# A change to a kernel

A Trainium2 kernel in raw Bass. Each change is traced through the code before it is run; then its result is given, and at the end why.

## The inputs

From the reference program:

~~~python
D_MODEL = 1024
BATCH = 1
SEQ = 512
DEPTH = 1
NSA_HEADS = 8
NSA_KV_GROUPS = 2
NSA_HEAD_DIM = 64
CMP_BLOCK = 32
CMP_STRIDE = 16
CMP_HIDDEN = 128
SEL_BLOCK = 64
SEL_TOPK = 8
WINDOW = 512
Q_BLOCK = 128
GLA_HEADS = 4
GLA_DK = 64
GLA_DV = 128
GLA_CHUNK = 64
GLA_LOWRANK = 16
GLA_TAU = 16.0
D_FF = 2816
EPS = 1e-6
NEG_INF = -1e30
FORCE = 1e9
NSA_Q_W = NSA_HEADS * NSA_HEAD_DIM
NSA_KV_W = NSA_KV_GROUPS * NSA_HEAD_DIM
GLA_K_W = GLA_HEADS * GLA_DK
GLA_V_W = GLA_HEADS * GLA_DV
D_MIX = NSA_Q_W + GLA_V_W
IN_SPLITS = (NSA_Q_W, NSA_KV_W, NSA_KV_W, NSA_KV_W, NSA_KV_W, NSA_KV_W, NSA_KV_W, NSA_HEADS * 3, GLA_K_W, GLA_K_W, GLA_V_W, GLA_V_W, GLA_LOWRANK)
D_IN_PROJ = sum(IN_SPLITS)
D_POOL = D_MODEL
POOL_GROUPS = 4
POOL_GROUP_DIM = D_POOL // POOL_GROUPS
POOL_WINDOWS = (2, 4, 8, 16)
D_MLSTM = D_MODEL
MLSTM_HEADS = 4
HEAD_DIM = D_MLSTM // MLSTM_HEADS
N_DIRS = 2
CONV_WIDTH = 5
CHUNK = 128
N_BRANCHES = 2
NEG_INIT = -1e30
_drawn_inputs = setup_inputs
def setup_inputs(seed=0):
    out = dict(first_inputs(seed))
    for name, value in second_inputs(seed + 1).items():
        if name != "x":
            out[name + "_2"] = value
    return out
def setup_inputs(seed=0):
    import zlib
    import numpy as np
    out = dict(_drawn_inputs(seed))
    spreads = {}
    factors = {'ffn1_norm': 3.915,
     'nsa_pe_k': 64.0,
     'nsa_pe_v': 32.961,
     'gla_norm': 21.793,
     'ffn2_norm': 5.996,
     'conv_qk_b_2': 8.0,
     'b_igate_2': 51.494,
     'nsa_w1_k': 5.354,
     'nsa_w2_k': 5.082}
    for name, (base, spread) in spreads.items():
        noise = np.random.default_rng([zlib.crc32(name.encode()), seed]).standard_normal(out[name].shape)
        drawn = base * np.exp(spread * noise) if base else spread * noise
        out[name] = __import__('jax').numpy.asarray(drawn.astype(out[name].dtype))
    for name, factor in factors.items():
        out[name] = (out[name] * factor).astype(out[name].dtype)
    return out
~~~

## The kernel

This version passes the check below. Parts that the changes do not touch are left out, as marked.

~~~python
from contextlib import ExitStack
import concourse.bass as bass
import numpy as np
from concourse import mybir
F32 = mybir.dt.float32
F32R = mybir.dt.float32r
I32 = mybir.dt.int32
ALU = mybir.AluOpType
ACT = mybir.ActivationFunctionType
AX = mybir.AxisListType
P = 128
T = 512
D = 1024
DC = D // P
TT = T // P
FF = 2816
FT = FF // P
EPS = 1e-6
NEG = -1e30
NH, NG, DH = 8, 2, 64
# ... lines 21 to 26 stand in the diff
NCH = T // MC
VW = MD + 1
Y_FREE = 2
# ... lines 30 to 34 left out
def kept(t):
    return t if t < MT_Q else t - HPG
RING = 3
POOL_ADDS = 6
PV_BANK = 4
# ... lines 40 to 58 left out
U_PA = U_MIX2 + 2
U_OUT = U_PA + 2 * DC
NUNITS = U_OUT + DC
# ... lines 62 to 68 stand in the diff
CONST_COLS = _at
FIRST_CONST = CONSTS["dist"][0]
PARAMS = {}
_at = 0
for _name, _width in (("g_ffn1", DC), ("g_mix", DC), ("g_ffn2", DC), ("g_final", DC), ("g_pre", DC),
                      ("g_post", DC), ("b_a", 2), ("g_gla", 1), ("pool_scale", DC), ("conv_w", 16 * CONV),
                      ("conv_b", 16), ("g_mlstm", DC), ("b_merge", 2 * DC), ("b_if", 1), ("pe", 32),
                      ("w2", 2 * DH), ("w_a2", GH * GDK)):
# ... lines 77 to 79 left out
class Chain:
    def __init__(self, engine, sem):
        self.engine, self.sem, self.n, self.offset = engine, sem, 0, 0
# ... lines 83 to 86 left out
    def enter(self, i, per):
        self.offset, self.per, self.first = i * per, per, self.n
    def leave(self, count):
        assert self.n - self.first == self.per, (self.n - self.first, self.per)
        self.n, self.offset = self.first + count * self.per, 0
def build(nc, dram, out):
    with ExitStack() as ctx:
        def sb(name, shape, dt=F32, scope=ctx):
            return scope.enter_context(nc.sbuf_tensor(name, shape, dt))
        def sem(name):
            return ctx.enter_context(nc.semaphore(name))
        ps = ctx.enter_context(nc.psum_tensor("ps", [P, 8, T], F32))
# ... lines 99 to 104 left out
        scr = sb("scr", [P, DC, T])
# ... lines 106 to 113 left out
        def c_(name):
            at, width = CONSTS[name]
            return const[:, at:at + width]
        def p_(name, a=0, b=None):
            at, width = PARAMS[name]
            return param[:, at + a:at + (width if b is None else b)]
        ident, ones = c_("ident"), c_("ones")
        g_both, g_square = both_col[:, 0:DC], both_col[:, DC:2 * DC]
        def weight(name, c):
            return g_both[:, c:c + 1] if name == "both" else p_(name, c, c + 1)
# ... lines 124 to 129 left out
        mixer = ExitStack()
        own = ExitStack()
        queries = sb("queries", [P, HPG, T], F32, own)
# ... lines 133 to 145 stand in the diff
        prob_t = sb("prob_t", [P, 4, T], F32, mixer)
        bias = sb("bias", [P, NG, T], F32, mixer)
        beyond = sb("beyond", [P, 2, T], F32, mixer)
# ... lines 149 to 157 stand in the diff
        psum_l = sb("psum_l", [P, 2 * RING], F32, mixer)
        decay = sb("decay", [P, 2, T], F32, mixer)
        gv_tok = sb("gv_tok", [P, TT, GH * GDV], F32, mixer)
        intra = sb("intra", [P, 2, 2, P], F32, mixer)
        state = sb("state", [P, 2, 2, GDV], F32, mixer)
        mixer.close()
# ... lines 164 to 194 left out
        m_lo = sb("m_lo", [P, DC, T], F32R, second)
        g_row = sb("g_row", [P, D], F32, second)
        second.close()
# ... lines 198 to 204 stand in the diff
            return proj[:, kept(t), :]
        kst_tok = proj[:, 0:2, :].rearrange("p a t -> p (a t)").rearrange("p (q d) -> p q d", q=TT)
        k_in, q_in = proj[:, kept(MT_GK):kept(MT_GK) + 2, :], proj[:, kept(MT_GQ):kept(MT_GQ) + 2, :]
        o_tok = proj[:, kept(MT_GV):kept(MT_GV) + GH, :]
        square_junk = scr[:, 2 * RING, :]
# ... lines 210 to 212 left out
        yb = scr[:, 0:2, :]
        a_tok, wk_tok, floor_tok = (scr[:, 6 + k // 2, k % 2 * 256:k % 2 * 256 + 256].rearrange("p (c r) -> p c r", c=NCH)
# ... lines 215 to 219 left out
        w1_in = sem("w1_in")
# ... lines 221 to 224 left out
        cmp_pe = sem("cmp_pe")
        gel_done = sem("gel_done")
        kvc_done = sem("kvc_done")
        cexp_ready, cexp_done, cprob_done = sem("cexp_ready"), sem("cexp_done"), sem("cprob_done")
        pct_done = [sem("pct_done_even"), sem("pct_done_odd")]
# ... lines 230 to 234 left out
        z_ready, gln_done, b_done, eb_done = sem("z_ready"), sem("gln_done"), sem("b_done"), sem("eb_done")
# ... lines 236 to 246 left out
        unit_done = sem("unit_done")
# ... lines 248 to 269 left out
        PAIRS = [(j, b, qt) for j in range(HPG) for b in range(2) for qt in range(TT)]
# ... lines 271 to 333 left out
        def _(sp):
# ... lines 335 to 352 left out
            for n, (tt, half) in enumerate(PIECES):
# ... lines 354 to 357 left out
                sp.dma_start(out[tt * P:(tt + 1) * P, half * T:(half + 1) * T], scr[:, n, :]).then_inc(out_sem, 16)
            sp.wait_ge(out_sem, 16 * len(PIECES))
        @block.gpsimd
        def _(pool):
# ... lines 362 to 376 left out
            for tt in range(TT):
                own = o_tok[:, tt, :].rearrange("p (h d) -> p h d", h=GH)
# ... lines 379 to 390 left out
        def _(pe):
# ... lines 392 to 422 left out
            def spread_columns(bank, columns):
                for q in range(TT):
                    mm = nc.tensor.matmul(ps[:, bank, q * P:(q + 1) * P], columns[:, q:q + 1].to_broadcast([P, P]),
                                          ident, start=True, stop=True)
# ... lines 427 to 493 left out
            def project():
                for u in range(MTILES):
# ... lines 496 to 500 left out
                    elif u == 2:
                        row_of_roots(1)
                    elif u == 3:
                        decay_arguments()
                    elif u == 4:
                        turn_gates()
                    elif u == 6:
                        compress(0)
                    elif u == 7:
                        compress(1)
                    elif u == 10:
                        compressed_heads()
                    elif u == 11:
                        turn_state_keys()
                    elif u == 12:
                        compressed_scores()
# ... lines 517 to 529 stand in the diff
                        turn_linear_values(1)
            def decay_arguments():
                pe.wait_ge(proj_done, 2 + MT_GATE + 1)
                r = slice(32, 32 + LOWR)
                for m in range(2):
                    nc.tensor.matmul(ps[:, 6 + m, :], p_("w_a2", m * P, (m + 1) * P)[r], tile_(MT_GATE)[r],
                                     start=True, stop=True).then_inc(z_ready, 1)
            def turn_gates():
                for tt in range(TT):
                    at = slice(tt * P, (tt + 1) * P)
                    mm = nc.tensor.transpose(ps[:, 4, tt * 3 * NH:(tt + 1) * 3 * NH], tile_(MT_GATE)[0:3 * NH, at],
                                             ident[0:3 * NH, 0:3 * NH])
                mm.then_inc(tok_ready, 1)
            def compress(s):
                pe.wait_ge(w1_in, 32)
                pe.wait_ge(rows_done, s + 1)
                for lp in range(CMP_BLOCK // 2):
                    mm = nc.tensor.matmul(ps[:, s, 0:NG * NCMP], w1[:, s, lp, :],
                                          rows[:, s, lp, :, :].rearrange("p g n -> p (g n)"),
                                          start=(lp == 0), stop=(lp == CMP_BLOCK // 2 - 1))
# ... lines 550 to 564 stand in the diff
                    pe.wait_ge(kst_done, m + 1)
                    for tt in range(TT):
                        at = slice(tt * P, (tt + 1) * P)
                        mm = nc.tensor.transpose(ps[:, m, at], gtmp[:, 4 * m, at], ident)
                    mm.then_inc(kst_turned, 1)
            def compressed_scores():
                pe.wait_ge(proj_done, 2 + MT_Q + HPG)
                pe.wait_ge(gln_done, 2)
                pe.wait_ge(kvc_done, 1)
                for qt in range(TT):
                    for h in range(NH):
# ... lines 576 to 582 stand in the diff
                for b, t in enumerate((MT_VS, MT_VW)):
                    pe.wait_ge(proj_done, 2 + t + 1)
                    for tt in range(TT):
# ... lines 586 to 599 stand in the diff
                for tt in range(TT):
                    at = slice(tt * P, (tt + 1) * P)
                    mm = nc.tensor.transpose(ps[:, GV_BANKS[h], at], tile_(MT_GV + h)[:, at], ident)
                mm.then_inc(gv_turned, 1)
            def scores(m):
                j, b, qt = PAIRS[m]
                w = (qt + 1) * P
                for g in range(NG):
                    r = slice(g * DH, (g + 1) * DH)
                    if m >= 1:
                        pe.wait_ge(neg_done, 2 * m - 1 + g)
                    nc.tensor.matmul(ps[:, g, 0:w], queries[r, j, qt * P:(qt + 1) * P],
                                     tile_((MT_KS, MT_KW)[b])[r, 0:w], start=True, stop=True
                                     ).then_inc(score_ready, 1)
            def attention():
                def turn(m):
                    j, b, qt = PAIRS[m]
                    for g in range(NG):
# ... lines 618 to 620 left out
                        for kt in range(qt + 1):
                            at = slice(kt * P, (kt + 1) * P)
                            mm = nc.tensor.transpose(ps[:, 2 + g, at], prob[:, 2 * (m % RING) + g, at], ident)
                        mm.then_inc(turn_ready, 1)
                def values(m):
                    j, b, qt = PAIRS[m]
# ... lines 627 to 629 left out
                    for kt in range(qt + 1):
                        for g in range(NG):
                            mm = nc.tensor.matmul(ps[g * DH:(g + 1) * DH, PV_BANK, qt * P:(qt + 1) * P],
                                                  v_tok[:, kt, b, g * DH:(g + 1) * DH],
                                                  prob_t[:, 2 * (m % 2) + g, kt * P:(kt + 1) * P],
# ... lines 635 to 643 stand in the diff
                    if tt:
                        pe.wait_ge(o_copied, tt)
                    for h, m, half in HEADS_OF:
                        r = slice(half * GDK, (half + 1) * GDK)
# ... lines 648 to 650 left out
                def state_addition(n):
                    if n:
                        pe.wait_ge(state_done, n)
                    tt, ck = n // 2, slice(n % 2 * GC, (n % 2 + 1) * GC)
                    for h, m, half in HEADS_OF:
                        r = slice(half * GDK, (half + 1) * GDK)
                        at = n % 2 * 2 * GDV + m * GDV
                        mm = nc.tensor.matmul(ps[r, ADD_BANK, at:at + GDV],
                                              kst_tok[ck, tt, m * P + half * GDK:m * P + (half + 1) * GDK],
                                              gv_tok[ck, tt, h * GDV:(h + 1) * GDV], start=True, stop=True,
                                              skip_group_check=True)
                    mm.then_inc(add_ready, 1)
                def linear_intra(tt):
                    pe.wait_ge(a_done, tt + 1)
                    for h, m, half in HEADS_OF:
                        at = O_AT + m * P
                        mm = nc.tensor.matmul(ps[:, HALF_BANK + half, at:at + P], intra[:, half, m, :],
                                              gv_tok[:, tt, h * GDV:(h + 1) * GDV], start=(m == 0), stop=False, skip_group_check=True)
                    mm.then_inc(i_used, 1)
                def linear_inter(n):
                    if n:
                        pe.wait_ge(state_done, n)
                        for h, m, half in HEADS_OF:
                            r = slice(half * GDK, (half + 1) * GDK)
                            ck, at = slice(n % 2 * GC, (n % 2 + 1) * GC), O_AT + m * P
                            mm = nc.tensor.matmul(ps[ck, HALF_BANK + half, at:at + P], q_in[r, m, n * GC:(n + 1) * GC],
                                                  state[r, m, n % 2, :], start=False, stop=False,
                                                  skip_group_check=True)
                        mm.then_inc(a_used, 1)
                def linear_turn(tt):
# ... lines 681 to 683 left out
                    for h, m, half in HEADS_OF:
                        at = (2 * half + m) * GDV
                        mm = nc.tensor.transpose(ps[:, GO_BANKS[tt], h * P:(h + 1) * P], o_tok[:, tt, at:at + GDV], ident)
                    mm.then_inc(go_turned, 1)
                def linear(m):
                    tt, step = m // LIN_SLOTS, m % LIN_SLOTS
                    if tt < TT:
                        if step == 0 and tt:
                            state_addition(2 * tt)
                        elif step == 1:
# ... lines 694 to 697 left out
                        elif step == 2:
                            linear_intra(tt)
                            linear_inter(2 * tt)
                        elif step == 3:
# ... lines 702 to 704 left out
                    elif 26 <= m < 26 + TT:
                        linear_turn(m - 26)
                for m in range(NPAIR):
# ... lines 708 to 714 stand in the diff
                    turn(m)
                    if m >= 1:
                        values(m - 1)
                values(NPAIR - 1)
            class Joined:
                def __init__(self, first, second):
                    self.first, self.second = first, second
                def __getitem__(self, at):
                    return (self.first if at[1] < HPG else self.second)[at]
            def to_stream(u0, n, hi, lo, ready):
                def two(i, chunks=None):
                    for j in range(2):
                        pe.wait_ge(x_done, DC * n + 2 * i + j - 1)
                        tile_unit(unit(u0 + j, 2, i), 2 + j, hi, lo, chunks if j == 0 else None, first=HPG)
# ... lines 729 to 734 left out
            def head_values(half):
                for n in range(V_UNITS):
                    u, _, slot = unit(U_VALUES[half] + n)
                    pe.wait_ge(w_lo_done, u + 1)
                    for kk in range(2):
                        k, at = 2 * n + kk, slice(kk * T, (kk + 1) * T)
                        if half == 0:
                            pe.wait_ge(raw_lo_done, DC * 3 + k + 1)
                        for tt in range(TT):
# ... lines 744 to 748 left out
                            tok, acc = slice(tt * P, (tt + 1) * P), ps[:, tt, :]
# ... lines 750 to 755 left out
            def turn_rows():
                pe.wait_ge(row_args, 1)
                pe.wait_ge(row_exp, 1)
                for n, (src, bank) in enumerate(((rows_of[3][0:64], 5), (rows_of[2][0:64], 6), (raw_f, 4))):
                    for c in range(NCH):
                        mm = nc.tensor.transpose(ps[:, bank, c * 64:(c + 1) * 64], src[:, c * MC:(c + 1) * MC],
                                                 ident[0:64, 0:64])
# ... lines 763 to 936 left out
        def _(act):
            def head(un):
# ... lines 939 to 941 left out
                nc.scalar.activation(w_hi[:, slot, :], w_raw[:, slot, :], ACT.Copy).then_inc(w_hi_done, 1)
# ... lines 943 to 946 left out
            def squares(n, lo, hi):
                for c in range(lo, hi):
# ... lines 949 to 952 left out
                    nc.scalar.activation(scr[:, c, :], x[:, c, :], ACT.Square).then_inc(sq_done, 1)
            def raw_head(n, c, gain):
# ... lines 955 to 958 left out
                nc.scalar.activation(h_hi[:, c, :], x[:, c, :], ACT.Copy, scale=weight(gain, c)).then_inc(raw_hi_done, 1)
            def root(n):
                act.wait_ge(ssq_done, n + 1)
                nc.scalar.activation(r_col[:, :], ps[:, 0, 0:TT], ACT.Sqrt, scale=1.0 / D, bias=c_("eps")).then_inc(rms_done, 1)
            def root_row(n):
                act.wait_ge(spread_done, n + 1)
                nc.scalar.activation(r_row[:, :], ps[:, 6 if n == 3 else 1, :], ACT.Copy).then_inc(r_row_done, 1)
            def root_of_both():
                act.wait_ge(ssq_done, 4)
                nc.scalar.activation(x_col[:, :], ps[:, 5, 0:TT], ACT.Sqrt, scale=1.0 / D, bias=c_("eps")).then_inc(rms_done, 1)
                act.wait_ge(mean_done, 1)
                nc.scalar.activation(r_col[:, :], g_col[:, 0:TT], ACT.Sqrt, scale=1.0 / D, bias=c_("eps")).then_inc(rms_done, 1)
            def stream_head(c):
                act.wait_ge(hn_done, c + 1)
                nc.scalar.activation(n_hi[:, c, :], ps[:, STREAM_BANKS[c % 2], :], ACT.Copy).then_inc(hn_hi_done, 1)
            def ffn(u0, n, norm_of, gain):
                def pair(i, first=False):
                    for f in range(2):
# ... lines 977 to 988 left out
                        nc.scalar.activation(hid_hi[:, bass.ds(2 * i + f, 1), :].rearrange("p a t -> p (a t)"),
                                             hid[:, f, :], ACT.Copy).then_inc(hid_hi_done, 1)
# ... lines 991 to 1013 left out
            def project():
                act.wait_ge(unit_done, U_PROJ)
                act.dma_start(w1[:, :, :, :].rearrange("p s l n -> p (s l n)"), dram["w1"]).then_inc(w1_in, 16)
                act.dma_start(cbias[:, :], dram["cbias"]).then_inc(w1_in, 16)
                def take(u):
                    head(unit(U_PROJ + u + 2))
                    if u == 1:
                        root(1)
                    elif u == 2:
                        root_row(1)
                    elif MT_GR < u <= MT_GR + GH:
                        linear_gate(u - 1)
# ... lines 1026 to 1028 left out
                for u in range(MTILES):
                    take(u)
                    if u == 3:
                        duplicate()
                    elif u == 4:
                        decay_arguments()
                    elif u == 5:
                        logarithms()
                    elif u in (6, 7):
                        decays(u - 6)
                    elif u == 8:
                        act.wait_ge(tok_ready, 1)
                        nc.scalar.activation(gate_tok[:, :, :].rearrange("p q c -> p (q c)"), ps[:, 4, 0:TT * 3 * NH],
                                             ACT.Sigmoid).then_inc(gate_done, 1)
# ... lines 1043 to 1058 stand in the diff
                    elif u == 21:
                        linear_values(0)
                        exponent(1)
                        linear_values(1)
            def linear_values(h):
                act.wait_ge(gv_turned, h + 1)
                nc.scalar.activation(gv_tok[:, :, h * GDV:(h + 1) * GDV],
                                     ps[:, GV_BANKS[h], :].rearrange("p (q d) -> p q d", q=TT), ACT.Copy
                                     ).then_inc(gv_copied, 1)
            def duplicate():
                act.wait_ge(proj_done, 2 + 2)
                for s in range(2):
                    for g in range(NG):
                        for half in range(2):
                            act.dma_start(dup[half * DH:(half + 1) * DH, 2 * s + g, :],
                                          tile_(MT_KC + s)[g * DH:(g + 1) * DH]).then_inc(dup_in, 16)
            def decay_arguments():
                for m in range(2):
                    act.wait_ge(z_ready, m + 1)
                    nc.scalar.activation(gtmp[:, 4 * m, :], ps[:, 6 + m, :], ACT.Identity, bias=p_("b_a", m, m + 1))
                    link(nc.scalar.activation(gtmp[:, 4 * m + 1, :], ps[:, 6 + m, :], ACT.Abs, bias=p_("b_a", m, m + 1)))
            def logarithms():
                for m in range(2):
                    link(nc.scalar.activation(gtmp[:, 4 * m + 2, :], gtmp[:, 4 * m + 1, :], ACT.Exp, scale=-1.0))
                for m in range(2):
                    nc.scalar.activation(gtmp[:, 4 * m + 1, :], gtmp[:, 4 * m + 2, :], ACT.Ln, bias=c_("one")
# ... lines 1085 to 1093 left out
            def exponent(m):
                w = (PAIRS[m][2] + 1) * P
                for g in range(NG):
# ... lines 1097 to 1100 left out
            def attention():
                def copy(m):
# ... lines 1103 to 1105 left out
                    for g in range(NG):
                        act.wait_ge(turn_ready, 2 * m + g + 1)
                        nc.scalar.activation(prob_t[:, 2 * (m % 2) + g, 0:w], ps[:, 2 + g, 0:w], ACT.Copy
                                             ).then_inc(prob_t_done, 1)
                def head_of(j):
                    act.wait_ge(oc_done, j + 1)
                    nc.scalar.activation(o_hi[:, j, :], ps[:, PV_BANK, :], ACT.Copy).then_inc(o_hi_done, 1)
# ... lines 1113 to 1122 left out
                def linear_head(h):
                    act.wait_ge(go_done, TT)
                    nc.scalar.activation(h_hi[:, 4 + h, :], gated_v[:, h, :], ACT.Copy).then_inc(go_hi, 1)
# ... lines 1126 to 1183 left out
            def scale_x(c):
                nc.scalar.activation(x[:, c, :], x[:, c, :], ACT.Copy, scale=p_("g_final", c, c + 1)).then_inc(xg_done, 1)
            def gate_logarithms():
# ... lines 1187 to 1191 left out
                nc.scalar.activation(rows_of[1], rows_of[2], ACT.Ln, bias=c_("one")).then_inc(row_l, 1)
            def row_exponentials():
# ... lines 1194 to 1200 left out
                nc.scalar.activation(row_i[0:64, :], raw_i, ACT.Copy).then_inc(row_exp, 1)
            def mlstm(h, units=True, core=True):
                p = h - 1
                def take(j, dst, func):
                    act.wait_ge(unit_done, U_HEADS + HEAD_UNITS * h + j + 1)
                    if dst is None:
                        dst = merged[:, bass.ds(2 * h + j - 4, 1), :].rearrange("p a t -> p (a t)")
                    nc.scalar.activation(dst, ps[:, head_bank(j, core), :], func).then_inc(ev_done, 1)
# ... lines 1209 to 1241 left out
                def y_head():
                    for e in range(2):
                        act.wait_ge(y_done, Y_FREE + 2 * p + e + 1)
                        nc.scalar.activation(y_hi[:, bass.ds(2 * p + e, 1), :].rearrange("p a t -> p (a t)"),
                                             yb[:, e, :], ACT.Copy).then_inc(y_hi_done, 1)
                before = {1: [lambda: decays(0), lambda: decays(1)], 6: [squared, root], HEAD_UNITS: [y_head]}
                for j in range(HEAD_UNITS + 1):
# ... lines 1249 to 1257 left out
                    for i in () if units else GATE_B_AT_ACT[j]:
# ... lines 1259 to 1262 left out
                        nc.scalar.activation(merged[:, i, :], ps[:, i % 2, :], ACT.Sigmoid,
                                             bias=p_("b_merge", DC + i, DC + i + 1)).then_inc(ev_done, 1)
# ... lines 1265 to 1268 left out
            def merge_a():
                with act.Fori(0, DC // 2) as i:
                    for j in range(2):
# ... lines 1272 to 1274 left out
                        nc.scalar.activation(gate[:, j, :], ps[:, 4 + 2 * j, :], ACT.Sigmoid,
                                             bias=p_("b_merge")[:, bass.ds(2 * i + j, 1)]).then_inc(mg_sig, 1)
# ... lines 1277 to 1279 left out
                        nc.scalar.activation(m_hi[:, at, :], merged[:, at, :], ACT.Copy).then_inc(m_hi_done, 1)
            def pooled():
                act.wait_ge(mg_done, DC + 2)
                act.dma_start(inv_count[:, :, :].rearrange("p w t -> p (w t)"), dram["inv_count"]).then_inc(inv_in, 16)
                def pool_head(c):
                    act.wait_ge(pool_done, c + 1)
                    nc.scalar.activation(y_hi[:, c, :], scr[:, c, :], ACT.Copy).then_inc(y_hi_done, 1)
                for j in range(DC):
# ... lines 1288 to 1293 left out
                    nc.scalar.activation(u_pad[:, j % 2, 8:8 + T], ps[:, 2 + j % 2, :], ACT.Copy).then_inc(ev_done, 1)
# ... lines 1295 to 1308 left out
                for n in range(2):
                    head(unit(U_MIX2 + n + 2))
                    for c in range(4 * n, 4 * n + 4):
                        act.wait_ge(y_done, Y_FREE + 2 * MH + c + 1)
                        nc.scalar.activation(y_hi[:, c, :], scr[:, c, :], ACT.Copy).then_inc(y_hi_done, 1)
# ... lines 1314 to 1329 left out
            def first_head(u):
                act.wait_ge(raw_full[u], 16)
                nc.scalar.activation(w_hi[:, u, :], w_raw[:, u, :], ACT.Copy).then_inc(w_hi_done, 1)
# ... lines 1333 to 1359 left out
        def _(dve):
# ... lines 1361 to 1424 left out
            def take(first, end):
                for u in range(first, end):
                    dve.wait_ge(unit_done, U_PROJ + u + 1)
                    if MT_GQ <= u < MT_Q + HPG:
                        dst = queries[:, u - MT_Q, :] if u >= MT_Q else tile_(u)
                        ins = nc.vector.scalar_tensor_tensor(dst, ps[:, project_bank(u), :], DH ** -0.5, r_row[:, :],
                                                             ALU.mult, ALU.mult)
                    else:
                        ins = nc.vector.tensor_tensor(tile_(u), ps[:, project_bank(u), :], r_row[:, :], ALU.mult)
# ... lines 1434 to 1439 stand in the diff
                take(0, 5)
                dve.wait_ge(dup_in, 8 * 16)
                for s in range(2):
                    for half in range(2):
                        r = slice(half * DH, (half + 1) * DH)
                        for part in range(2):
                            tok = dup[r, 2 * s:2 * s + 2, :].rearrange("p g (n c) -> p c g n", c=16)
                            src = tok[:, half:16:2, :, part:part + NCMP]
                            pos = p_("pe", s * 16 + part * 8, s * 16 + part * 8 + 8)[r].unsqueeze(2).unsqueeze(3)
                            ins = nc.vector.tensor_tensor(rows[r, s, part * 8:part * 8 + 8, :, :], src,
                                                          pos.to_broadcast([DH, 8, NG, NCMP]), ALU.add)
                    ins.then_inc(rows_done, 1)
                take(5, 7)
                for m in range(2):
# ... lines 1454 to 1456 left out
                    nc.vector.tensor_tensor_scan(s[3], c_("keep"), s[2], 0.0, ALU.mult, ALU.add).then_inc(b_done, 1)
                take(7, 8)
                for m in range(2):
# ... lines 1460 to 1462 left out
                    last = b3[:, :, GC - 1:GC].to_broadcast([P, T // GC, GC])
                    nc.vector.tensor_tensor(s[2].rearrange("p (n c) -> p n c", c=GC), last, b3, ALU.subtract
                                            ).then_inc(kst_diff, 1)
                take(8, 10)
                for m in range(2):
# ... lines 1468 to 1471 left out
                    dve.wait_ge(eb_done, 2 * m + 2)
                    nc.vector.tensor_tensor(k_in[:, m, :], k_in[:, m, :], s[1], ALU.mult)
# ... lines 1474 to 1481 stand in the diff
                    dve.wait_ge(kst_turned, m + 1)
                    nc.vector.tensor_copy(kst_tok[:, :, m * P:(m + 1) * P],
                                          ps[:, m, :].rearrange("p (q d) -> p q d", q=TT)).then_inc(kst_copied, 1)
                take(12, 13)
                dve.wait_ge(cmp_pe, 4)
                dve.wait_ge(w1_in, 32)
# ... lines 1488 to 1499 stand in the diff
                for b in range(2):
                    dve.wait_ge(tok_ready, 2 + b)
                    nc.vector.tensor_copy(v_tok[:, :, b, :], ps[:, 4 + b, :].rearrange("p (q d) -> p q d", q=TT)
                                          ).then_inc(tok_done, 1)
                take(14, 15)
                dve.wait_ge(gate_done, 1)
                dve.wait_ge(cexp_done, 1)
                chain.link(nc.vector.tensor_reduce(c_sum[:, :], sc3, AX.X, ALU.add))
# ... lines 1508 to 1522 stand in the diff
            def biases(j):
                if j:
                    dve.wait_ge(neg_done, 2 * PER_J * j)
                for g in range(NG):
                    h = j + HPG * g
                    ins = nc.vector.tensor_scalar(bias[:, g, :], c_("dist"), c_("slope")[:, h:h + 1], None, ALU.mult)
                ins.then_inc(bias_done, 1)
                dve.wait_ge(bias_done, j + 1)
            def negative(m):
                j, b, qt = PAIRS[m]
                w = (qt + 1) * P
                for g in range(NG):
# ... lines 1535 to 1541 left out
            def attention():
                def finish(m):
                    j, b, qt = PAIRS[m]
                    w, r = (qt + 1) * P, 2 * (m % RING)
# ... lines 1546 to 1548 left out
                    for g in range(NG):
                        h = j + HPG * g
                        nc.vector.tensor_scalar(prob[:, r + g, 0:w], prob[:, r + g, 0:w], psum_l[:, r + g:r + g + 1],
                                                gate_tok[:, qt, 3 * h + b + 1:3 * h + b + 2], ALU.mult, ALU.mult
                                                ).then_inc(prob_done, 1)
                def tail_of(j):
                    dve.wait_ge(o_hi_done, j + 1)
                    nc.vector.tensor_tensor(o_lo[:, j, :], ps[:, PV_BANK, :], o_hi[:, j, :].bitcast(F32),
                                            ALU.subtract).then_inc(o_lo_done, 1)
                def linear_mask(tt):
# ... lines 1559 to 1561 left out
                    nc.vector.copy_predicated(intra[:, :, :, :],
                                              c_("gmask").bitcast(I32).unsqueeze(1).unsqueeze(1).to_broadcast([P, 2, 2, P]),
                                              ps[:, HALF_BANK:HALF_BANK + 2, 0:O_AT].rearrange("p e (m t) -> p e m t", m=2)).then_inc(a_done, 1)
                def linear_state(n):
# ... lines 1566 to 1570 left out
                    for m in range(2):
# ... lines 1572 to 1575 left out
                        else:
                            end = n * GC + GC - 1
# ... lines 1578 to 1584 left out
                def linear_out(tt):
                    dve.wait_ge(go_turned, tt + 1)
                    dve.wait_ge(gr_done, GH)
                    own = gated_v[:, :, tt * P:(tt + 1) * P]
# ... lines 1589 to 1708 left out
            def mlstm(h, units=True, core=True):
# ... lines 1710 to 1725 left out
                def gate_product(e):
                    dve.wait_ge(ev_done, HEAD_UNITS * h + 6 + e + 3)
                    og = merged[:, bass.ds(2 * h + e, 1), :].rearrange("p a t -> p (a t)")
                    nc.vector.tensor_tensor(og, og, scr[:, 4 + e, :], ALU.mult).then_inc(og_done, 1)
# ... lines 1730 to 1856 left out
            def pooled():
# ... lines 1858 to 1860 left out
                def tail(c, first):
                    dve.wait_ge(y_hi_done, first + c + 1)
                    nc.vector.tensor_tensor(y_lo[:, c, :], scr[:, c, :], y_hi[:, c, :].bitcast(F32), ALU.subtract
                                            ).then_inc(y_lo_done, 1)
                for c in range(DC):
# ... lines 1866 to 1877 left out
                    nc.vector.tensor_tensor(scr[:, c, :], scr[:, c, :], u[:, 8:8 + T], ALU.subtract).then_inc(pool_done, 1)
# ... lines 1879 to 1889 left out
            def output():
                dve.wait_ge(g_row_in, 16)
                dve.wait_ge(xt_done, DC)
                for n, (tt, half) in enumerate(PIECES):
# ... lines 1894 to 1896 left out
                    nc.vector.scalar_tensor_tensor(scr[:, n, :], ps[:, n, :], r_col[:, tt:tt + 1], g_row[:, half * T:(half + 1) * T],
# ... lines 1898 to 1920 left out
            chain.link(nc.vector.tensor_tensor(g_square, p_("g_final"), p_("g_final"), ALU.mult))
            nc.vector.tensor_tensor(g_both, p_("g_final"), p_("g_pre"), ALU.mult).then_inc(both_done, 1)
# ... lines 1923 to 1935 left out
def constants():
    c = np.zeros((P, CONST_COLS), np.float32)
    def put(name, value):
        at, width = CONSTS[name]
        c[:, at:at + width] = value
    p = np.arange(P)
    put("ident", np.eye(P))
# ... lines 1943 to 1945 left out
    dist = p[:, None] - (np.arange(T)[None, :] - (T - P))
    put("dist", np.where(dist >= 0, dist, 256 * -NEG))
    put("keep", (np.arange(T) % GC != 0)[None, :])
# ... lines 1949 to 1962 stand in the diff
    inv = np.stack([1.0 / (np.clip(tok + (w - 1 - w // 2), 0, T - 1) - np.clip(tok - w // 2, 0, T - 1) + 1)
                    for w in POOL_W]).astype(np.float32)
# ... lines 1965 to 1967 left out
    return c, cbias, inv, row_const
# ... lines 1969 to 1977 left out
def layout(i):
    i = {k: np.asarray(v) for k, v in i.items()}
    split = np.cumsum([NH * DH] + [NG * DH] * 6 + [NH * 3, GH * GDK, GH * GDK, GH * GDV, GH * GDV, LOWR])
    q, kc, vc, ks, vs, kw, vw, gn, gq, gk, gv, gr, ga = np.split(i["w_in"][0], split[:-1], axis=1)
    q = q.reshape(D, NG, HPG, DH).transpose(0, 2, 1, 3).reshape(D, NH * DH)
# ... lines 1983 to 1985 left out
    w_out = np.concatenate([w_out[:NH * DH].reshape(NG, HPG, DH, D).transpose(1, 0, 2, 3).reshape(NH * DH, D),
                            w_out[NH * DH:]], axis=0)
    w2 = i["w_in_2"][0]
    sizes = [D] * 7 + [16, D, D]
    u_a, z_a, q2, k2, v2, o2, z_b, gates, g_a, g_b = np.split(w2, np.cumsum(sizes)[:-1], axis=1)
# ... lines 1991 to 2012 left out
    def put(name, value, rows=slice(None)):
        at, width = PARAMS[name]
# ... lines 2015 to 2035 left out
    w1 = np.stack([i["nsa_w1_k"][0], i["nsa_w1_v"][0]]).reshape(2, CMP_BLOCK // 2, P, CMP_HID)
    w1 = w1.transpose(2, 0, 1, 3).reshape(P, -1)
    const, cbias, inv, row_const = constants()
# ... lines 2039 to 2052 left out
~~~

## The check

Each version is built for the chip and then run in the instruction-level simulator with its race detector on. The run must end, and the outputs must be finite and agree with the reference within bounds. A version can fail by a data race, a semaphore race, a deadlock, NaN or inf, wrong values, a read of memory that it has not written, or a refusal by the build. The simulator fills memory that was never written with NaN and refuses most reads of bytes that still belong to an earlier tile. The race detector takes semaphore waits and drains, with what follows from them, as order. Queue order serves between TensorE's matmuls and transposes, except in the row-tile case below; on another engine it does not order a compute instruction's write after an earlier compute instruction's read, whatever the distance. It also counts as data races, when nothing orders them, two engines on one PSUM bank and 32-partition quadrant, reads included; two matmuls from different row tiles of one tiling mode into one bank and quadrant; and two Pool instructions in which different Q7 cores both read or both write the same 16 partitions, the cores being counted from each operand's start partition. A wait on an engine's compute instruction covers its earlier compute instructions. Most reads of SBUF or PSUM bytes last written under another tensor's name are refused, padding included.

## Change 1, to the kernel above

~~~diff
--- before.py
+++ after.py
@@ -21,6 +21,7 @@
 HPG = NH // NG
 CMP_BLOCK, CMP_STRIDE, CMP_HID = 32, 16, 128
 NCMP = (T - CMP_BLOCK) // CMP_STRIDE + 1
+NC32 = NCMP + 1
 GH, GDK, GDV, GC = 4, 64, 128, 64
 LOWR = 16
 MH, MD, MC = 4, 256, 128
@@ -62,7 +63,7 @@
 CONSTS = {}
 _at = 0
 for _name, _width in (("ident", P), ("ones", P), ("eps", 1), ("one", 1), ("dist", T), ("keep", T),
-                      ("gmask", P), ("cvalid", TT * NCMP), ("slope", NH), ("upper", P), ("lower", P),
+                      ("gmask", P), ("cvalid", TT * NC32), ("slope", NH), ("upper", P), ("lower", P),
                       ):
     CONSTS[_name] = (_at, _width)
     _at += _width
@@ -133,13 +134,13 @@
         own.close()
         o_hi = sb("o_hi", [P, HPG, T], F32R, mixer)
         own = ExitStack()
-        cbias = sb("cbias", [P, TT * NH * NCMP], F32, own)
+        cbias = sb("cbias", [P, TT * NH * NC32], F32, own)
         own.close()
         o_lo = sb("o_lo", [P, HPG, T], F32R, mixer)
         own = ExitStack()
         w1 = sb("w1", [P, 2, CMP_BLOCK // 2, CMP_HID], F32, own)
         own.close()
-        pc_t = sb("pc_t", [NCMP, NH, T], F32, mixer)
+        pc_t = sb("pc_t", [P, NG, T], F32, mixer)
         own = ExitStack()
         gtmp = sb("gtmp", [P, 8, T], F32, own)
         own.close()
@@ -149,9 +150,10 @@
         proj = sb("proj", [P, MTILES - HPG, T], F32, mixer)
         v_tok = sb("v_tok", [P, TT, 2, NG * DH], F32, mixer)
         gate_tok = sb("gate_tok", [P, TT, 3 * NH], F32, mixer)
-        gel = sb("gel", [P, 2, NG * NCMP], F32, mixer)
-        kc_t = sb("kc_t", [P, NCMP], F32, mixer)
-        vc_tok = sb("vc_tok", [NCMP, NG, DH], F32, mixer)
+        gel = sb("gel", [P, 2, NG * NC32], F32, mixer)
+        gel_four = sb("gel_four", [P, NG, HPG * NC32], F32, mixer)
+        kc_t = sb("kc_t", [P, NC32], F32, mixer)
+        vc_tok = sb("vc_tok", [P, NG, DH], F32, mixer)
         c_max = sb("c_max", [P, TT * NH], F32, mixer)
         c_sum = sb("c_sum", [P, TT * NH], F32, mixer)
         nmax = sb("nmax", [P, 2 * RING], F32, mixer)
@@ -198,7 +200,7 @@
         dup = scr[:, 0:4, :]
         rows = scr[:, 4:8, :].rearrange("p a t -> p (a t)")[:, 0:2 * 16 * NG * NCMP].rearrange(
             "p (s l g n) -> p s l g n", s=2, l=16, g=NG)
-        c_score = scr[:, 0:2, :].rearrange("p a t -> p (a t)")[:, 0:TT * NH * NCMP].rearrange(
+        c_score = scr[:, 0:2, :].rearrange("p a t -> p (a t)").rearrange(
             "p (q h n) -> p q h n", q=TT, h=NH)
         prob = scr[:, 0:2 * RING, :]
         def tile_(t):
@@ -517,13 +519,11 @@
                     elif u == 13:
                         turn_values()
                     elif u == 17:
-                        turn_compressed(0)
-                    elif u == 19:
-                        turn_compressed(4)
+                        turn_compressed()
                     elif u == 20:
                         pe.wait_ge(kst_copied, 2)
                         scores(0)
-                        pe.wait_ge(pct_done[1], NH // 2)
+                        pe.wait_ge(pct_done[1], 1)
                         turn_linear_values(0)
                     elif u == 21:
                         scores(1)
@@ -550,15 +550,13 @@
                 mm.then_inc(cmp_pe, 1)
             def compressed_heads():
                 pe.wait_ge(gate_done, 1)
-                pe.wait_ge(gel_done, 2)
+                pe.wait_ge(gel_done, 2 + NG)
                 for g in range(NG):
                     at = slice(g * NCMP, (g + 1) * NCMP)
                     nc.tensor.matmul(ps[g * DH:(g + 1) * DH, 4, 0:NCMP], p_("w2", 0, DH), gel[:, 0, at],
                                      start=True, stop=True)
                 for g in range(NG):
-                    at = slice(g * NCMP, (g + 1) * NCMP)
-                    mm = nc.tensor.matmul(ps[0:NCMP, 5, g * DH:(g + 1) * DH], gel[:, 1, at], p_("w2", DH, 2 * DH),
-                                          start=True, stop=True)
+                    mm = nc.tensor.matmul(ps[:, 5, g * DH:(g + 1) * DH], gel_four[:, g, :], p_("w2", DH, 2 * DH), start=True, stop=True)
                 mm.then_inc(cmp_pe, 1)
             def turn_state_keys():
                 for m in range(2):
@@ -576,7 +574,7 @@
                         g, j = h // HPG, h % HPG
                         r = slice(g * DH, (g + 1) * DH)
                         at = (qt * HPG + j) * 32
-                        mm = nc.tensor.matmul(ps[:, 6 + g, at:at + NCMP], queries[r, j, qt * P:(qt + 1) * P],
+                        mm = nc.tensor.matmul(ps[:, 6 + g, at:at + NC32], queries[r, j, qt * P:(qt + 1) * P],
                                               kc_t[r, :], start=True, stop=True)
                 mm.then_inc(cmp_pe, 1)
             def turn_values():
@@ -586,14 +584,13 @@
                         at = slice(tt * P, (tt + 1) * P)
                         mm = nc.tensor.transpose(ps[:, 4 + b, at], tile_(t)[:, at], ident)
                     mm.then_inc(tok_ready, 1)
-            def turn_compressed(first):
+            def turn_compressed():
                 pe.wait_ge(cprob_done, 1)
                 pe.wait_ge(tok_done, 2)
-                for h in range(first, first + 4):
-                    if h >= 4:
-                        pe.wait_ge(pct_done[h % 2], h // 2 - 1)
+                for g in range(NG):
                     for qt in range(TT):
-                        mm = nc.tensor.transpose(ps[0:NCMP, 4 + h % 4, qt * P:(qt + 1) * P], c_score[:, qt, h, :], ident)
+                        four = c_score[:, qt, g * HPG:(g + 1) * HPG, :].rearrange("p h n -> p (h n)")
+                        mm = nc.tensor.transpose(ps[:, 4 + g, qt * P:(qt + 1) * P], four, ident)
                     mm.then_inc(cmp_pe, 1)
             def turn_linear_values(h):
                 pe.wait_ge(proj_done, 2 + MT_GV + h + 1)
@@ -635,9 +632,10 @@
                                                   start=(m % PER_J == 0), stop=False, skip_group_check=True)
                     mm.then_inc(pv_done, 1)
                     if m % PER_J == PER_J - 1:
+                        r = slice(j * NC32, (j + 1) * NC32)
                         for g in range(NG):
-                            mm = nc.tensor.matmul(ps[g * DH:(g + 1) * DH, PV_BANK, :], vc_tok[:, g, :],
-                                                  pc_t[:, g * HPG + j, :], start=False, stop=True, skip_group_check=True)
+                            mm = nc.tensor.matmul(ps[g * DH:(g + 1) * DH, PV_BANK, :], vc_tok[r, g, :],
+                                                  pc_t[r, g, :], start=False, stop=True, skip_group_check=True)
                         mm.then_inc(oc_done, 1)
                 def linear_scores(tt):
                     tok = slice(tt * P, (tt + 1) * P)
@@ -708,7 +706,7 @@
                     if m + 2 < NPAIR:
                         scores(m + 2)
                     if m == 0:
-                        pe.wait_ge(pct_done[0], NH // 2)
+                        pe.wait_ge(pct_done[0], 1)
                         turn_linear_values(2)
                         turn_linear_values(3)
                     linear(m)
@@ -1043,16 +1041,20 @@
                     elif u == 9:
                         for s in range(2):
                             act.wait_ge(cmp_pe, s + 1)
-                            nc.scalar.activation(gel[:, s, :], ps[:, s, 0:NG * NCMP],
+                            nc.scalar.activation(gel[:, s, 0:NG * NCMP], ps[:, s, 0:NG * NCMP],
                                                  ACT.Gelu_apprx_tanh).then_inc(gel_done, 1)
+                        act.wait_ge(gel_done, 2)
+                        for g in range(NG):
+                            own = gel[:, 1, g * NCMP:g * NCMP + NC32].unsqueeze(1).to_broadcast([P, HPG, NC32])
+                            nc.scalar.activation(gel_four[:, g, :].rearrange("p (j n) -> p j n", j=HPG), own, ACT.Copy
+                                                 ).then_inc(gel_done, 1)
                     elif u == 14:
                         act.wait_ge(cexp_ready, 1)
                         flat = c_score.rearrange("p q h n -> p (q h n)")
                         nc.scalar.activation(flat, flat, ACT.Exp).then_inc(cexp_done, 1)
-                    elif u in (17, 19):
-                        for h in (1, 3) if u == 17 else (5, 7):
-                            act.wait_ge(cmp_pe, 5 + h)
-                            nc.scalar.activation(pc_t[:, h, :], ps[0:NCMP, 4 + h % 4, :], ACT.Copy).then_inc(pct_done[1], 1)
+                    elif u == 18:
+                        act.wait_ge(cmp_pe, 6)
+                        nc.scalar.activation(pc_t[:, 1, :], ps[:, 5, :], ACT.Copy).then_inc(pct_done[1], 1)
                     elif u == 20:
                         load_exponential()
                         exponent(0)
@@ -1434,6 +1436,8 @@
                     ins.then_inc(proj_done, 1)
             def beside_projections():
                 nc.vector.memset(intra[:, :, :, :], 0.0)
+                nc.vector.memset(gel[:, :, NG * NCMP:], 0.0)
+                nc.vector.memset(kc_t[:, NCMP:], 0.0)
                 inverse(1)
                 dve.wait_ge(r_row_done, 2)
                 dve.wait_ge(rest_in, 16)
@@ -1474,8 +1478,8 @@
                     nc.vector.tensor_tensor(q_in[:, m, :], q_in[:, m, :], decay[:, m, :], ALU.mult)
                 take(10, 11)
                 dve.wait_ge(cmp_pe, 3)
-                nc.vector.tensor_copy(kc_t[:, :], ps[:, 4, 0:NCMP])
-                nc.vector.tensor_copy(vc_tok[:, :, :].rearrange("p g d -> p (g d)"), ps[0:NCMP, 5, 0:NG * DH]
+                nc.vector.tensor_copy(kc_t[:, 0:NCMP], ps[:, 4, 0:NCMP])
+                nc.vector.tensor_copy(vc_tok[:, :, :].rearrange("p g d -> p (g d)"), ps[:, 5, 0:NG * DH]
                                       ).then_inc(kvc_done, 1)
                 take(11, 12)
                 for m in range(2):
@@ -1488,12 +1492,12 @@
                 cb = cbias[:, :].rearrange("p (q h n) -> p q h n", q=TT, h=NH)
                 for g in range(NG):
                     hs = slice(g * HPG, (g + 1) * HPG)
-                    psc = ps[:, 6 + g, :].rearrange("p (q h n) -> p q h n", q=TT, h=HPG)[:, :, :, 0:NCMP]
+                    psc = ps[:, 6 + g, :].rearrange("p (q h n) -> p q h n", q=TT, h=HPG)
                     ins = nc.vector.tensor_tensor(c_score[:, :, hs, :], psc, cb[:, :, hs, :], ALU.add)
                 chain.link(ins)
                 sc3 = c_score.rearrange("p q h n -> p (q h) n")
                 def rep_(v):
-                    return v.unsqueeze(2).to_broadcast([P, TT * NH, NCMP])
+                    return v.unsqueeze(2).to_broadcast([P, TT * NH, NC32])
                 chain.link(nc.vector.tensor_reduce(c_max[:, :], sc3, AX.X, ALU.max))
                 nc.vector.tensor_tensor(sc3, sc3, rep_(c_max[:, :]), ALU.subtract).then_inc(cexp_ready, 1)
                 take(13, 14)
@@ -1508,15 +1512,13 @@
                 chain.link(nc.vector.reciprocal(c_max[:, :], c_sum[:, :]))
                 g0 = gate_tok[:, :, :].rearrange("p q (h b) -> p (q h) b", b=3)[:, :, 0]
                 chain.link(nc.vector.tensor_tensor(c_sum[:, :], c_max[:, :], g0, ALU.mult))
-                valid = c_("cvalid").rearrange("p (q n) -> p q n", q=TT).unsqueeze(2).to_broadcast([P, TT, NH, NCMP])
+                valid = c_("cvalid").rearrange("p (q n) -> p q n", q=TT).unsqueeze(2).to_broadcast([P, TT, NH, NC32])
                 chain.link(nc.vector.tensor_tensor(c_score, c_score, valid, ALU.mult))
                 nc.vector.tensor_tensor(sc3, sc3, rep_(c_sum[:, :]), ALU.mult).then_inc(cprob_done, 1)
-                take(15, 17)
-                for h in range(0, NH, 2):
-                    if h % 4 == 0:
-                        take(17 + h // 2, 19 + h // 2)
-                    dve.wait_ge(cmp_pe, 5 + h)
-                    nc.vector.tensor_copy(pc_t[:, h, :], ps[0:NCMP, 4 + h % 4, :]).then_inc(pct_done[0], 1)
+                take(15, 19)
+                dve.wait_ge(cmp_pe, 5)
+                nc.vector.tensor_copy(pc_t[:, 0, :], ps[:, 4, :]).then_inc(pct_done[0], 1)
+                take(19, 21)
                 biases(0)
                 negative(0)
                 take(21, 22)
@@ -1949,14 +1951,14 @@
     k, q = p[:, None], p[None, :]
     put("gmask", (k <= q) & (k // GC == q // GC))
     t = np.arange(T).reshape(TT, P).T
-    end = np.arange(NCMP) * CMP_STRIDE + CMP_BLOCK - 1
-    valid = end[None, None, :] <= t[:, :, None]
+    end = np.arange(NC32) * CMP_STRIDE + CMP_BLOCK - 1
+    valid = (end[None, None, :] <= t[:, :, None]) & (np.arange(NC32) < NCMP)
     put("cvalid", valid.reshape(P, -1))
     slopes = np.exp2(-8.0 * np.arange(1, NH + 1) / NH)
     put("slope", -slopes[None, :])
     put("upper", np.where(k <= q, 0.0, NEG))
     put("lower", np.where(k >= q, 0.0, NEG))
-    center = np.arange(NCMP) * CMP_STRIDE + (CMP_BLOCK - 1) / 2.0
+    center = np.arange(NC32) * CMP_STRIDE + (CMP_BLOCK - 1) / 2.0
     cbias = -slopes[None, None, :, None] * (t[:, :, None, None] - center[None, None, None, :])
     cbias = np.where(valid[:, :, None, :], cbias, NEG).astype(np.float32).reshape(P, -1)
     tok = np.arange(T)
~~~

### Trace

1. Hunks in order.
- `NC32 = NCMP + 1`: NCMP = 31, NC32 = 32.
- `cvalid`: 4*32 columns.
- SBUF: `cbias` is [P,1024]. `pc_t` changes from [31,8,512] to [P,2,512]. `gel` is [P,2,64], `gel_four` [P,2,128] is new, `kc_t` is [P,32], and `vc_tok` is [P,2,64].
- `c_score`: all 1024 columns of `scr[:, 0:2]`.
- PE schedule: one `turn_compressed()` at u 17; the `pct_done[1]` wait becomes 1.
- `compressed_heads`: waits `gel_done` 4; bank 5 is written on all partitions.
- `compressed_scores`: 32 columns each in banks 6 and 7.
- `turn_compressed`: banks 4 and 5, `cmp_pe` 5 and 6.
- Output matmul: operands in rows 32j to 32j+31. The `pct_done[0]` wait becomes 1.
- ACT: two copies to `gel_four`; `pc_t[:, 1]` is copied at u 18.
- DVE: two memsets, wider copies and softmax, `pc_t[:, 0]` after `cmp_pe` 5.
- Constants: column 31 is invalid.

2. Does the padding of `gel` exist before it is read? ACT writes columns 0 to 61. `gel_four` reads 0:32 for g=0 and 31:63 for g=1, so column 62 comes from the DVE memset `gel[:, :, NG * NCMP:]`. ACT waits `cmp_pe` 1, PE's compress waits `rows_done` 1, and DVE reaches that increment after the memset. ACT's own writes are covered by `act.wait_ge(gel_done, 2)`. The increments after it bring the count to 4, which PE waits for. The `kc_t` column 31 memset precedes `kvc_done` on DVE, which PE waits for. These reads are ordered.

3. Are the padded values harmless? `kc_t` column 31 is zero, so its score is 0, and `cbias` there is NEG. The exponential is then masked by `valid`, which is false for n=31. Row 31 of `vc_tok` for g=0 holds a finite value of the other group and meets a zero probability. The arithmetic holds.

4. Shapes of the packed form: `four` is [128, 4*32]; its transpose gives rows 32j+n. `gel_four` as the stationary operand gives `vc_tok` the same rows. For j=0, 1 and 3 the slices are 0:32, 32:64 and 96:128, and h = 4g+j matches in both. The Trainium skill's TensorE page admits tile starts 0/32/64/96. Does a row tile at 32j conflict in bank 4? Both g of one j use the same row tile, and the preceding K=128 matmul is of another tiling mode. `linear_inter` likewise adds K=64 rows 64:128 after the K=128 `linear_intra` in one bank. The wait before the next j's first write to bank 4 is in left-out lines 627-629, so nothing is claimed about it.

5. Counts: `cmp_pe` goes 1 and 2 (compress), 3 (heads), 4 (scores), 5 and 6 (turns). DVE waits 3, 4, 5; ACT waits 1, 2, 6. Each `pct_done` reaches 1, as PE waits. ACT at u 18 needs PE's u 17 block, which needs `cprob_done`, issued by DVE after `take(14, 15)`. DVE then goes through `take(15, 19)` and `cmp_pe` 5. No cycle appears in the printed waits.

6. Banks: `turn_compressed` waits `tok_done` 2, so DVE has left banks 4 and 5. Banks 6 and 7 were last read by the DVE score add, covered by `cprob_done`. `GV_BANKS` is left out; the old waits on odd and even heads pair banks 5/7 and 4/6 with the two uses. Later writes to `prob` over `c_score` follow PE's transposes: ACT waited `cmp_pe` 6, and `scores(0)` comes after them on PE.

7. SBUF layout. Does shrinking `pc_t` move anything? The tensors stand on a stack: `w1` is entered in `own`, `own.close()` frees it, and `pc_t` is placed at the same start. `w1` takes 2*16*128*4 = 16384 bytes per partition. The old `pc_t` took 8*512*4 = 16384 as well, thus exactly covering it. The new one takes 2*512*4 = 4096. With X as the start:
- `w1`: X to X+16384.
- `pc_t`: X to X+4096.
- `gtmp`, 16384 bytes: X+4096 to X+20480.
So `gtmp` rows 0 to 5 now lie on `w1` columns 1024 to 4095. Before the change `gtmp` began at X+16384, clear of it.

8. Are `w1` and `gtmp` live together? ACT's `project` starts with `act.dma_start(w1...)` counted on `w1_in`. At u 4 ACT runs `decay_arguments`, writing `gtmp[:, 4 * m, :]` and `gtmp[:, 4 * m + 1, :]`. For m=0, rows 0 and 1 are X+4096 to X+8192, the `w1` columns 1024:2048, which are s=0, lp 8 to 15. For m=1, rows 4 and 5 are X+12288 to X+16384, s=1, lp 8 to 15. PE reads all of `w1` in `compress(0)` at u 6 and `compress(1)` at u 7, later in the program.

9. Does anything order the load before ACT's write? Before its first `gtmp` write, `decay_arguments` waits only `z_ready`. PE raises that at u 3 after `proj_done`; its `w1_in` wait is inside `compress` at u 6, and DVE's is after `take(12, 13)`. The earlier DMAs of `duplicate` have their own semaphore. Issuing the load on ACT's queue is no completion: the DMA page makes the full completion semaphore the only proof that data landed. So DMA write and ACT write to the same bytes are unordered.

10. And against the PE read? `compress(0)` waits `w1_in` 32 and `rows_done` 1. DVE's rows depend on `dup_in`, whose transfers ACT issued at u 3, before the `gtmp` writes. Neither wait covers ACT's u 4 activations, so this pair is unordered also. If the ACT write lands first, PE meets bytes last written under the name `gtmp`, which is a refused read; otherwise weights would be overwritten.

11. Other growth: `gel_four` adds 1024 bytes and `pc_t` releases 12288, so space is no concern. `cbias` at 4096 bytes stays under `o_lo`'s 8192.

12. Weighing: the packing, padding and counts hold. The lost cover over `w1` does not. The first meeting is ACT's `gtmp` write at u 4 against the unawaited `w1` DMA, unordered on every schedule; the refused `w1` read at u 6 comes after it. A data race is expected, with the stale-name read as the nearest alternative.

Verdict before the run: it fails with a data race (chance of passing: 4 in 100).

### Result

The version failed with a data race.

~~~text
RaceCondition: Single-core race (core 0)
WRITE(gtmp) without proper synchronization with prior op WRITE(w1) that updates w1_in to 16, but this WRITE only waited on w1_in >= 0. The prior op is SDMA packets on HWDGE queue of Activation (qActDynamicHW) engines 0,1,2,3,4,5,6,7,8,9,10,11,12,13,14,15 (#3 on engine 0).
Prior Instruction I-5348 : ACT DMACopy wait:S[unit_done]>=66 out=[dt.float32@w1_set:[[4096, 128], [1, 4096]]] in=[dt.float32@in_w1_set:[[4096, 128], [1, 4096]]] queue=qActDynamicHW mode=Copy oob_is_err=True cce_op=AluOpType.bypass single_packet=False ant_dge_precooked=True  update:S[w1_in]+=16
Current Instruction I-5379 : ACT Activation wait:S[z_ready]>=1 out=[dt.float32@gtmp_set:[[4096, 128], [1, 512]]] in=[dt.float32@ps_set+3072:[[4096, 128], [1, 512]], dt.float32@param_set+48:[[596, 128], [1, 1]], 1, 0] func=ActivationFunctionType.Identity 
~~~

## Trying a fix

Steps 7 to 9 found this: prior I-5348 loads `w1` on ACT's queue (`w1_in` to 16), current I-5379 writes `gtmp` after only `z_ready` 1. The repair must again keep 16384 bytes before `gtmp`; moving waits instead would leave step 10's overwritten weights.

~~~diff
--- before.py
+++ after.py
@@ -142,4 +142,6 @@
         own.close()
         pc_t = sb("pc_t", [P, NG, T], F32, mixer)
+        gel_four = sb("gel_four", [P, NG, HPG * NC32], F32, mixer)
+        w1_rest = sb("w1_rest", [P, 22, P], F32, mixer)
         own = ExitStack()
         gtmp = sb("gtmp", [P, 8, T], F32, own)
@@ -152,5 +154,4 @@
         gate_tok = sb("gate_tok", [P, TT, 3 * NH], F32, mixer)
         gel = sb("gel", [P, 2, NG * NC32], F32, mixer)
-        gel_four = sb("gel_four", [P, NG, HPG * NC32], F32, mixer)
         kc_t = sb("kc_t", [P, NC32], F32, mixer)
         vc_tok = sb("vc_tok", [P, NG, DH], F32, mixer)
~~~

`pc_t`, `gel_four` and `w1_rest` take 4096 + 1024 + 11264 = 16384 bytes, so `gtmp` starts where `w1` ends. `gel_four` now lies on `w1`, but ACT fills it only after `cmp_pe` 2, behind both compress reads. Space grows by a few dozen bytes over the passing kernel. The remaining risks are the early memsets of `gel` and `kc_t` at shifted addresses, and a later fault in the 32-row matmuls. A pass is likelier than not. Chance of passing: 80 in 100.

The patched version passed the check.

The run confirms that `gtmp`, moved clear of `w1`, passes; the patched version was not run on a chip. The patch cures the fault by placement, adds no wait and keeps the packing. It gives up the 11264 bytes of `w1_rest`, which is never used. "The repair must again keep 16384 bytes before `gtmp`" is too strong: any place clear of `w1` and of the other tensors then in use or being loaded would serve. "moving waits instead would leave step 10's overwritten weights" holds for a wait on the load alone; `gtmp` writes ordered after both compress reads (`cmp_pe` 2) would spare the weights too, though ACT's work at u 4 and u 5 would then have to come later. Moving `gel_four` was not tested alone.

## Why change 1 failed

The deciding rule is the Trainium skill's DMA page: only the full completion increment shows that data has landed. Before the change, `pc_t` as `[NCMP, NH, T]` covered `w1` exactly, so placement alone kept `gtmp` away and no wait was needed.

By that rule a chip can be harmed too: late DMA data destroys the gate values in `gtmp`, or an early DMA leaves weights that ACT overwrites, likely before PE reads them (not run).

The trace in hindsight. The forecast was right. Step 7 decided it with the layout, and steps 8 and 9 name the very pair in the message. The bytes, rows and columns counted in steps 7 and 8 hold.

Step 10's "this pair is unordered also" rests on left-out lines: PE's waits inside `project` before `compress` are not printed, so an edge from ACT's later work to PE cannot be excluded. Its "otherwise weights would be overwritten" is wrong as an alternative: the weights are lost to PE when the ACT write lands before the read, and a write after the read does them no harm. Step 6 guesses at `GV_BANKS`, and step 4 leaves open the waits inside `values`; the patched version's pass shows no fault at either place.

The failing run settles that no hidden wait orders the load before the first `gtmp` write. The patched version puts `gtmp` clear of `w1`, so step 10's second pair is absent there.

To carry over. When a tensor shrinks on a stack of scopes, recompute the start of the tensors after it: it may have been covering a closed scope whose DMA or readers are still pending. Then check that every write of each tensor that slides onto it, on each engine that writes it, is ordered after that DMA's full semaphore and after the last reader, by waits or drains and what follows from them.
